# A change to a kernel

A Trainium2 kernel in Tile for eight cores. Each change is traced through the code before it is run; then its result is given, and at the end why.

## The inputs

From the reference program:

~~~python
D_MODEL = 1024
BATCH = 1
SEQ = 512
DEPTH = 2
EPS = 1e-6
HEAD_DIM = 64
MIX_WIDTH = D_MODEL
N_GROUPS = 4
GROUP_WIDTH = MIX_WIDTH // N_GROUPS
POOL_WINDOWS = (2, 4, 8, 16)
POOL_GROUP = GROUP_WIDTH // len(POOL_WINDOWS)
SWA_Q_HEADS = GROUP_WIDTH // HEAD_DIM
SWA_KV_HEADS = 2
SWA_GQA = SWA_Q_HEADS // SWA_KV_HEADS
SWA_WINDOW = 128
SWA_BLOCK = SWA_WINDOW
CONV_WIDTH = 3
DIFF_HEADS = GROUP_WIDTH // HEAD_DIM
DIFF_QK_DIM = HEAD_DIM // 2
DIFF_V_DIM = HEAD_DIM
Q_BLOCK = 128
SPLITS = (GROUP_WIDTH,
          SWA_Q_HEADS * HEAD_DIM, SWA_KV_HEADS * HEAD_DIM, SWA_KV_HEADS * HEAD_DIM,
          GROUP_WIDTH, GROUP_WIDTH, GROUP_WIDTH,
          DIFF_HEADS * 2 * DIFF_QK_DIM, DIFF_HEADS * 2 * DIFF_QK_DIM, DIFF_HEADS * DIFF_V_DIM)
IN_PROJ_WIDTH = sum(SPLITS)
PEER_HEADS = 8
PEER_KEYS = 128
PEER_EXPERTS = PEER_KEYS * PEER_KEYS
PEER_QUERY_DIM = 256
PEER_HALF = PEER_QUERY_DIM // 2
PEER_TOPK = 16
PEER_TOKEN_BLOCK = 128
_drawn_inputs = setup_float32
def setup_float32(seed: int = 0) -> dict:
    key = jax.random.key(0)
    ks = jax.random.split(key, 24)
    nrm = lambda k, shape, scale: jax.random.normal(k, shape, jnp.float32) * scale
    gain = lambda k, shape: 1.0 + 0.02 * jax.random.normal(k, shape, jnp.float32)
    L = DEPTH
    return {
        "x": nrm(ks[0], (BATCH, SEQ, D_MODEL), 1.0),
        "norm1_g": gain(ks[1], (L, D_MODEL)),
        "w_in": nrm(ks[2], (L, D_MODEL, IN_PROJ_WIDTH), D_MODEL ** -0.5),
        "w_pool": nrm(ks[3], (L, len(POOL_WINDOWS), POOL_GROUP, POOL_GROUP), POOL_GROUP ** -0.5),
        "swa_q_norm": gain(ks[4], (L, HEAD_DIM)),
        "swa_k_norm": gain(ks[5], (L, HEAD_DIM)),
        "swa_sinks": nrm(ks[6], (L, SWA_Q_HEADS), 1.0),
        "conv_w": nrm(ks[7], (L, CONV_WIDTH, GROUP_WIDTH), CONV_WIDTH ** -0.5),
        "diff_q_norm": gain(ks[8], (L, DIFF_QK_DIM)),
        "diff_k_norm": gain(ks[9], (L, DIFF_QK_DIM)),
        "lam_q1": nrm(ks[10], (L, DIFF_QK_DIM), 0.1),
        "lam_k1": nrm(ks[11], (L, DIFF_QK_DIM), 0.1),
        "lam_q2": nrm(ks[12], (L, DIFF_QK_DIM), 0.1),
        "lam_k2": nrm(ks[13], (L, DIFF_QK_DIM), 0.1),
        "out_norm_g": gain(ks[14], (L, MIX_WIDTH)),
        "w_out": nrm(ks[15], (L, MIX_WIDTH, D_MODEL), MIX_WIDTH ** -0.5),
        "norm2_g": gain(ks[16], (L, D_MODEL)),
        "w_query": nrm(ks[17], (L, D_MODEL, PEER_HEADS * PEER_QUERY_DIM), D_MODEL ** -0.5),
        "sub_keys": nrm(ks[18], (L, 2, PEER_KEYS, PEER_HALF), PEER_HALF ** -0.5),
        "peer_u": nrm(ks[19], (L, PEER_EXPERTS, D_MODEL), D_MODEL ** -0.5),
        "peer_v": nrm(ks[20], (L, PEER_EXPERTS, D_MODEL), PEER_HEADS ** -0.5),
    }
def setup_float32(seed=0):
    import zlib
    import numpy as np
    out = dict(_drawn_inputs(seed))
    spreads = {}
    factors = {'swa_q_norm': 2.946,
     'swa_k_norm': 2.768,
     'swa_sinks': 8.0,
     'diff_q_norm': 2.854,
     'diff_k_norm': 2.723}
    for name, (base, spread) in spreads.items():
        noise = np.random.default_rng([zlib.crc32(name.encode()), seed]).standard_normal(out[name].shape)
        drawn = base * np.exp(spread * noise) if base else spread * noise
        out[name] = __import__('jax').numpy.asarray(drawn.astype(out[name].dtype))
    for name, factor in factors.items():
        out[name] = (out[name] * factor).astype(out[name].dtype)
    return out
def setup_inputs():
    return {k: jnp.asarray(v).astype(jnp.bfloat16) for k, v in setup_float32(0).items()}
~~~

## The kernel

This version passes the check below. Parts that the changes do not touch are left out, as marked.

~~~python
import math
import numpy as np
import concourse.bass as bass
from concourse import mybir
BF = mybir.dt.bfloat16
F32 = mybir.dt.float32
HF = mybir.dt.float16
U32 = mybir.dt.uint32
OP = mybir.AluOpType
AF = mybir.ActivationFunctionType
AX = mybir.AxisListType
RG = [list(range(8))]
ALL = ("core_a", "core_b", "hbm")
EPS = 1e-6
NEG = -1.0e30
def input_shard_spec():
    return {
        "x": (None, ALL, None),
        "w_query": (None, None, ALL),
        "peer_u": (None, ALL, None),
        "peer_v": (None, ALL, None),
    }
# ... lines 23 to 57 left out
        bs = np.where((dist >= 0) & (dist < 128), -sb * dist, NEG)
        b0 = np.where(j >= 128, bs, NEG)
# ... lines 60 to 69 left out
        per.append(np.concatenate([bs, b0, kd, own, prev], axis=1))
        first.append(own0)
    return shared_arr.astype(np.float32), offs, np.stack(per).astype(np.float32), np.stack(first).astype(np.float16)
CELLS = ((0, 1, 16), (1, 1, 8), (2, 2, 5), (4, 4, 3), (8, 8, 1))
POFF = {"bs": (0, 256), "b0": (256, 256), "kd": (512, 512), "own": (1024, 128), "prev": (1152, 128)}
def kernel(tc, ins, outs):
    nc = tc.nc
    V, S, PE = nc.vector, nc.scalar, nc.tensor
# ... lines 78 to 93 left out
    with tc.tile_pool(name="cst", bufs=1) as cst, \
            tc.tile_pool(name="wk", bufs=1) as wk, \
            tc.tile_pool(name="big", bufs=1) as big, \
            tc.tile_pool(name="psa", bufs=4, space=bass.MemoryType.PSUM) as psa, \
            tc.tile_pool(name="psb", bufs=2, space=bass.MemoryType.PSUM) as psb, \
            tc.manual_schedule():
        def P1(shape, dt=F32):
            return psa.tile(shape, dt, name="p1", tag="p1")
        def P2(shape, dt=F32):
            return psb.tile(shape, dt, name="p2", tag="p2")
        def W(shape, dt, name, bufs=1, tag=None):
            return wk.tile(shape, dt, name=name, tag=tag or name, bufs=bufs)
        def load(out_, in_, eng=None, after=None):
            d = (eng or nc.sync).dma_start(out=out_, in_=in_)
            if after is not None:
                tc.add_manual_dep(d.ins, after.ins.name, mybir.DependencyInfo(mybir.DependencyClass.Sync, mybir.DependencyReason.DATA), reason="paced load")
            return d
        x_nat = wk.tile([64, 1024], BF, name="x_nat", tag="rsnd", bufs=2)
        load(x_nat[:], ins["x"][0])
        sh = cst.tile([128, sh_np.shape[1]], BF, name="sh")
        load(sh[:], sh_d[:])
        def C(k):
            o, n = OFFS[k]
            return sh[:, o:o + n]
        ident = C("ident")
        epsc = cst.tile([128, 1], F32, name="epsc")
        V.memset(epsc[:], EPS)
        g1s, g2s = [], []
        small = [dict(), dict()]
        def load_gain(name, l):
            t = cst.tile([128, 8], BF, name="%s%d_b" % (name, l))
            load(t[:], ins[name][l].rearrange("(c p) -> p c", p=128), S if name == "norm1_g" and l == 0 else None)
            return t
        g1 = [load_gain("norm1_g", 0), None]
        def wi_loads(l):
            t = W([128, 8, 640], BF, "wi")
            src = ins["w_in"][l]
            def sl(j, off):
                return lambda after=None: load(t[:, :, j * 64:j * 64 + 64], src[:, bass.ds(off, 64)].rearrange("(c p) f -> p c f", p=128), after=after)
            return t, [sl(2, kv * 64 + 512), sl(3, uu * 64 + 1792), sl(0, uu * 64 + 256), sl(1, uu * 64 + 1536),
                       sl(7, uu * 64), sl(8, kv * 64 + 640), sl(9, uu * 64 + 2048),
                       sl(4, uu * 64 + 768), sl(5, uu * 64 + 1280), sl(6, uu * 64 + 1024)]
        wi, wl = wi_loads(0)
        for f in wl[:4]:
            f()
        def PC(k):
            o, n = POFF[k]
            return per[:, o:o + n]
        def small_loads(l, eng=None):
            d = {}
            nm = lambda s: "%s%d" % (s, l)
            gq = cst.tile([128, 2], BF, name=nm("gq"))
            V.memset(gq[:], 0.0)
            load(gq[0:64, 0:1], ins["swa_q_norm"][l].unsqueeze(1), eng)
            load(gq[64:96, 0:1], ins["diff_q_norm"][l].unsqueeze(1))
            load(gq[96:128, 0:1], ins["diff_q_norm"][l].unsqueeze(1), eng)
            load(gq[0:64, 1:2], ins["swa_k_norm"][l].unsqueeze(1))
            load(gq[64:96, 1:2], ins["diff_k_norm"][l].unsqueeze(1), eng)
            load(gq[96:128, 1:2], ins["diff_k_norm"][l].unsqueeze(1))
            d["gq"] = gq
            snb = cst.tile([128, 1], BF, name=nm("snb"))
            load(snb[:], ins["swa_sinks"][l][bass.ds(uu, 1)].unsqueeze(0).broadcast_to([128, 1]))
            d["snb"] = snb
            lamv = cst.tile([128, 4, 32], BF, name=nm("lamv"))
            for j, n in enumerate(("lam_q1", "lam_k1", "lam_q2", "lam_k2")):
                load(lamv[:, j, :], ins[n][l].unsqueeze(0).broadcast_to([128, 32]), eng if j % 2 else None)
            d["lamv"] = lamv
            cwb = cst.tile([64, 3], BF, name=nm("cwb"))
            load(cwb[:], ins["conv_w"][l][:, bass.ds(uu * 64, 64)].rearrange("k c -> c k"))
            d["cwb"] = cwb
            wp = cst.tile([64, 64], BF, name=nm("wp"))
            load(wp[:], ins["w_pool"][l][bass.ds(uu, 1)].rearrange("o c d -> c (o d)"))
            d["wp"] = wp
            gyb = cst.tile([128, 2], BF, name=nm("gyb"))
            og = ins["out_norm_g"][l]
            for m in range(4):
                load(gyb[(m % 2) * 64:(m % 2) * 64 + 64, m // 2:m // 2 + 1], og[bass.ds(uu * 64 + m * 256, 64)].unsqueeze(1))
            d["gyb"] = gyb
            skn = cst.tile([128, 2, 128], BF, name=nm("skn"))
            load(skn[:], ins["sub_keys"][l].rearrange("c k h -> k c h"))
            d["skn"] = skn
            return d
        def small_a(l, d):
            nm = lambda s: "%s%d" % (s, l)
            gq = d["gq"]
            g4 = cst.tile([128, 4], F32, name=nm("g4"))
            V.memset(g4[:], 0.0)
            V.tensor_scalar(g4[0:64, 0:1], gq[0:64, 0:1], 64.0 ** -0.5, None, OP.mult)
            V.tensor_scalar(g4[64:96, 1:2], gq[64:96, 0:1], 32.0 ** -0.5, None, OP.mult)
            V.tensor_scalar(g4[96:128, 2:3], gq[96:128, 0:1], 32.0 ** -0.5, None, OP.mult)
            V.tensor_copy(g4[:, 3:4], gq[:, 1:2])
            d["g4"] = g4
            sn = cst.tile([128, 1], F32, name=nm("sn"))
            V.tensor_copy(sn[:], d["snb"][:])
            d["sn"] = sn
        def small_b(l, d):
            nm = lambda s: "%s%d" % (s, l)
            lamv = d["lamv"]
            pr = cst.tile([128, 2, 32], F32, name=nm("lampr"))
            V.tensor_tensor(pr[:], lamv[:, 0::2, :], lamv[:, 1::2, :], OP.mult)
            ls = cst.tile([128, 4], F32, name=nm("lams"))
            V.tensor_reduce(ls[:, 0:2], pr[:], AX.X, OP.add)
            S.activation(ls[:, 2:4], ls[:, 0:2], AF.Exp)
            li = 0.8 - 0.6 * math.exp(-0.3 * l)
            nl = cst.tile([128, 1], F32, name=nm("nlam"))
            V.tensor_tensor(nl[:], ls[:, 3:4], ls[:, 2:3], OP.subtract)
            V.tensor_scalar(nl[:], nl[:], -li, None, OP.add)
            d["nlam"] = nl
            cw = cst.tile([64, 3], F32, name=nm("cw"))
            V.tensor_copy(cw[:], d["cwb"][:])
            dg = cst.tile([64, 3, 64], BF, name=nm("dgw"))
            for k in range(3):
                V.tensor_scalar(dg[:, k, :], ident[0:64, 0:64], cw[:, k:k + 1], None, OP.mult)
            d["dgw"] = dg
        def small_c(l, d):
            nm = lambda s: "%s%d" % (s, l)
            li = 0.8 - 0.6 * math.exp(-0.3 * l)
            gy = cst.tile([128, 2], F32, name=nm("gy"))
            V.tensor_copy(gy[:], d["gyb"][:])
            V.tensor_scalar(gy[64:128, 1:2], d["gyb"][64:128, 1:2], 1.0 - li, None, OP.mult)
            d["gy"] = gy
            ps = P1([128, 2, 128], BF)
            for c in range(2):
                PE.transpose(ps[:, c, :], d["skn"][:, c, :], ident)
            skT = cst.tile([128, 2, 128], BF, name=nm("skT"))
            V.tensor_copy(skT[:], ps[:])
            d["skT"] = skT
        def W2K(name):
            return big.tile([128, 1024], BF, name=name, tag="w2k", bufs=34)
        def wo_loads(l):
            ts, fs = [], []
            for u in range(4):
                for j in range(2):
                    t = W2K("wo")
                    ts.append(t)
                    for h in range(2):
                        r = j * 512 + h * 256 + u * 64
                        fs.append(lambda after=None, t=t, h=h, r=r: load(t[h * 64:h * 64 + 64, :], ins["w_out"][l, r:r + 64, :], after=after))
            return ts, fs
        def load_wq(l, after=None):
            t = W([128, 8, 256], BF, "wq")
            load(t[:], ins["w_query"][l].rearrange("(c p) f -> p c f", p=128), after=after)
            return t
        def load_u(l, k, after=None):
            t = W2K("un")
            load(t[:], ins["peer_u"][l, k * 128:(k + 1) * 128, :], after=after)
            return t
        def load_v(l, k, after=None):
            t = W2K("vt")
            load(t[:], ins["peer_v"][l, k * 128:(k + 1) * 128, :], after=after)
            return t
        def transpose_u(un, k):
            ps = P1([128, 8, 128], BF)
            for c in range(8):
                PE.transpose(ps[:, c, :], un[:, c * 128:(c + 1) * 128], ident)
            t = big.tile([128, 8, 128], BF, name="ut", tag="w2k", bufs=34)
            if k % 2:
                V.tensor_copy(t[:], ps[:])
            else:
                S.copy(t[:], ps[:])
            return t
        def coll(out_, in_, sem_kw=None, **kw):
            with tc.collective(replica_groups=RG, shared_outs=[out_], sems=1) as cc:
                (r,) = cc.sems
                inc = cc.remote_dma_broadcast_einops(out_, in_, remote_sem=r, **kw)
                cc.wait_inc(r, inc, acquire=[out_])
        def rsqrt(dst, src):
            S.activation(dst, src, AF.Ln, bias=epsc[:, 0:1])
            S.activation(dst, dst, AF.Exp, scale=-0.5)
        def warm(n):
            ps = P1([128, 512])
            for _ in range(n):
                PE.matmul(ps[:], lhsT=ident, rhs=sh[:, 0:512], start=True, stop=True)
        def norm_T(x32, g, xa, t0, n):
            sq = W([128, 8, n], BF, "sqn%d" % n)
            S.activation(sq[:], x32[:, :, t0:t0 + n], AF.Square)
            ms = P1([128, n])
            for c in range(8):
                PE.matmul(ms[:], lhsT=C("ones"), rhs=sq[:, c, :], start=(c == 0), stop=(c == 7))
            xg = W([128, 8, n], F32, "xg", bufs=2, tag="rs")
            V.tensor_tensor(xg[:], x32[:, :, t0:t0 + n], g[:].unsqueeze(2).broadcast_to([128, 8, n]), OP.mult)
            rs = W([128, n], F32, "rsn%d" % n)
            rsqrt(rs[:], ms[:])
            xn = W([128, 8, n], HF, "xn%d" % n)
            last = V.tensor_tensor(xn[:], xg[:], rs[:].unsqueeze(1).broadcast_to([128, 8, n]), OP.mult)
            coll(xa[:].rearrange("p c (r t) -> p c r t", r=8)[:, :, :, t0:t0 + n], xn[:], repeat="R p c t -> S p c R t")
            return last
        def new_xa():
            return W([128, 8, 512], HF, "xa")
        xps = P1([128, 8, 64], BF)
        for c in range(8):
            PE.transpose(xps[:, c, :], x_nat[:, c * 128:(c + 1) * 128], ident[0:64, 0:64])
        S.preload_act_table_set("natural_log_exp_and_others")
        x32 = W([128, 8, 64], F32, "x32", bufs=2)
# ... lines 288 to 294 left out
        per = cst.tile([128, per_np.shape[2]], BF, name="per")
        load(per[:], per_d[bass.ds(uu, 1)].rearrange("o p f -> p (o f)"))
        own0 = cst.tile([128, 128], HF, name="own0")
        load(own0[:], first_d[bass.ds(uu, 1)].rearrange("o p f -> p (o f)"))
        sm = small_loads(0, S)
        uns = [load_u(0, k) for k in range(10)]
        wo, wl = wo_loads(0)
        for f in wl:
# ... lines 303 to 307 left out
        tkt = cst.tile([128, 182], U32, name="tkt")
        load(tkt[:], tk_d[:])
        iot = cst.tile([128, 128, 16], BF, name="iot")
        load(iot[:].rearrange("p a b -> p (a b)"), io_d[:])
        zt = cst.tile([128, 16], BF, name="zt")
        V.memset(zt[:], 0.0)
        for l in range(2):
            uts = {}
            def turn(*ks):
                for k in ks:
                    uts[k] = transpose_u(uns[k], k)
            small_a(l, sm)
            if l == 1:
                turn(0, 1, 2)
                small_b(l, sm)
                small_c(l, sm)
                turn(3, 4, 5, 6)
            def proj(c0, m):
                ps = P1([m, 512])
                for c in range(8):
                    last = PE.matmul(ps[:], lhsT=wi[:, c, c0:c0 + m], rhs=xa[:, c, :], start=(c == 0), stop=(c == 7))
                return ps, last
            def sqr(ps):
                sq = W([128, 512], BF, "sq2", bufs=2)
                S.activation(sq[:], ps, AF.Square)
                return sq
            def stat(sq, blk):
                ms = P1([128, 512])
                PE.matmul(ms[:], lhsT=C(blk), rhs=sq[:], start=True, stop=True)
                rs = W([128, 512], F32, "rs", bufs=2)
                rsqrt(rs[:], ms[:])
                return rs
            vt = W([128, 4, 192], HF, "vtok")
            def vproj(n):
                ps = P1([128, 192])
                for c in range(8):
                    PE.matmul(ps[:], lhsT=xa[:, c, n * 128:(n + 1) * 128], rhs=wi[:, c, 448:640], start=(c == 0), stop=(c == 7))
                (V.tensor_copy if n == 0 else S.copy)(vt[:, n, :], ps[:])
            kps, ki = proj(128, 128)
            if l == 1:
                uns += [load_u(1, k, ki) for k in range(10, 16)]
            ksq = sqr(kps[:])
            qps, _ = proj(0, 128)
            qsq = sqr(qps[:])
            krs = stat(ksq, "blkq")
            vproj(0)
            qrs = stat(qsq, "blkq")
            kn = W([128, 512], HF, "kn")
            V.scalar_tensor_tensor(kn[:], kps[:], sm["g4"][:, 3:4], krs[:], OP.mult, OP.mult)
            qn = []
            for j in range(3):
                t = W([128, 512], HF, "qn%d" % j)
                V.scalar_tensor_tensor(t[:], qps[:], sm["g4"][:, j:j + 1], qrs[:], OP.mult, OP.mult)
                qn.append(t)
            vproj(1)
            sps = P2([128, 4, 256])
            for n in range(4):
                PE.matmul(sps[:, n, :], lhsT=ident, rhs=PC("b0" if n == 0 else "bs"), start=True, stop=False)
                k0 = 0 if n == 0 else (n - 1) * 128
                PE.matmul(sps[:, n, 128 if n == 0 else 0:256], lhsT=qn[0][:, n * 128:(n + 1) * 128], rhs=kn[:, k0:(n + 1) * 128], start=False, stop=True)
            mx = W([128, 4], F32, "mx")
            V.tensor_reduce(mx[:], sps[:], AX.X, OP.max)
            nm = W([128, 4], F32, "nm")
            V.tensor_scalar(nm[:], mx[:], sm["sn"][:, 0:1], -1.0, OP.max, OP.mult)
            pb = W([128, 4, 256], HF, "pb", tag="ob")
            se = W([128, 4], F32, "se")
            es = W([128, 4], F32, "es")
            S.activation(es[:], nm[:], AF.Exp, bias=sm["sn"][:, 0:1])
            for n in range(4):
                S.activation(pb[:, n, :], sps[:, n, :], AF.Exp, bias=nm[:, n:n + 1], accum_out=se[:, n:n + 1])
            dws = [None] * 4
            def diff_scores(n):
                nk = (n + 1) * 128
                dps = P1([128, 2, 256]) if n < 2 else P2([128, 2, 512])
                for m in range(2):
                    PE.matmul(dps[:, m, 0:nk], lhsT=C("sel2"), rhs=PC("kd")[:, 0:nk], start=True, stop=False)
                    PE.matmul(dps[:, m, nk - 128:nk], lhsT=ident, rhs=C("tri"), start=False, stop=False)
                    PE.matmul(dps[:, m, 0:nk], lhsT=qn[1 + m][:, n * 128:(n + 1) * 128], rhs=kn[:, 0:nk], start=False, stop=True)
                dm = W([128, 2], F32, "dm", bufs=4)
                V.tensor_reduce(dm[:], dps[:, :, 0:nk], AX.X, OP.max, negate=True)
                pd = W([128, 2, 512], HF, "pd", bufs=4, tag="wr")
                sd = W([128, 2], F32, "sd", bufs=4)
                for m in range(2):
                    S.activation(pd[:, m, 0:nk], dps[:, m, 0:nk], AF.Exp, bias=dm[:, m:m + 1], accum_out=sd[:, m:m + 1])
                dws[n] = (pd, sd)
            def diff_diag(n):
                pd, sd = dws[n]
                rd = W([128, 2], F32, "rd", bufs=4)
                V.reciprocal(rd[:], sd[:])
                V.tensor_tensor(rd[:, 1:2], rd[:, 1:2], sm["nlam"][:], OP.mult)
                dd = W([128, 2, 128], HF, "dd", bufs=4)
                for m in range(2):
                    V.tensor_scalar(dd[:, m, :], ident, rd[:, m:m + 1], None, OP.mult)
                dws[n] = (pd, dd)
            diff_scores(0)
            diff_scores(1)
            diff_scores(3)
            vproj(2)
            vproj(3)
            if l == 0:
                small_b(l, sm)
            hc, _ = proj(256, 128)
            cs = W([64, 512], F32, "cs", bufs=2, tag="ai")
            S.copy(cs[:], hc[64:128, :])
            zc = W([64, 514], HF, "zc")
            bps, _ = proj(384, 64)
            bs = W([64, 512], F32, "bsb", bufs=2, tag="ai")
            S.copy(bs[:], bps[:])
            V.tensor_tensor(es[:], es[:], se[:], OP.add)
            V.reciprocal(es[:], es[:])
            db = W([128, 4, 128], HF, "db")
            for n in range(4):
                V.tensor_scalar(db[:, n, :], ident, es[:, n:n + 1], None, OP.mult)
            diff_scores(2)
            V.memset(zc[:, 0:2], 0.0)
            V.tensor_tensor(zc[:, 2:514], hc[0:64, :], cs[:], OP.mult)
            dps2 = P1([64, 512])
            for n in range(4):
                PE.matmul(dps2[:, n * 128:(n + 1) * 128], lhsT=vt[:, n, 0:64], rhs=own0[:] if n == 0 else PC("own"), start=True, stop=(n == 0))
                if n:
                    PE.matmul(dps2[:, n * 128:(n + 1) * 128], lhsT=vt[:, n - 1, 0:64], rhs=PC("prev"), start=False, stop=True)
            dpl = W([64, 512], HF, "dpl")
            S.copy(dpl[:], dps2[:])
            wtb = W([128, 4, 2, 128], HF, "wtb", tag="ws")
            tps = P2([128, 4, 2, 128])
            for n in range(4):
                for j in range(2):
                    PE.matmul(tps[:, n, j, :], lhsT=pb[:, n, j * 128:(j + 1) * 128], rhs=db[:, n, :], start=True, stop=True)
            diff_diag(0)
            diff_diag(1)
            V.tensor_copy(wtb[:, 0:2], tps[:, 0:2])
            S.copy(wtb[:, 2:4], tps[:, 2:4])
            diff_diag(3)
            diff_diag(2)
            y0 = P1([128, 512])
            PE.matmul(y0[0:64, :], lhsT=sm["wp"][:], rhs=dpl[:], start=True, stop=True)
            y1 = P1([128, 512])
            for k in range(3):
                PE.matmul(y1[0:64, :], lhsT=sm["dgw"][:, k, :], rhs=zc[:, k:k + 512], start=(k == 0), stop=(k == 2))
            wds = {}
            def diff_tr(n):
                pd, dd = dws[n]
                tp = P1([128, 4, 128])
                for kb in range(n + 1):
                    for m in range(2):
                        PE.matmul(tp[:, kb, :], lhsT=pd[:, m, kb * 128:(kb + 1) * 128], rhs=dd[:, m, :], start=(m == 0), stop=(m == 1))
                wd = W([128, 4, 128], HF, "wd", bufs=2)
                (V.tensor_copy if n % 2 else S.copy)(wd[:, 0:n + 1, :], tp[:, 0:n + 1, :])
                wds[n] = wd
            def diff_pv(n):
                for kb in range(n + 1):
                    PE.matmul(y1[64:128, n * 128:(n + 1) * 128], lhsT=vt[:, kb, 128:192], rhs=wds[n][:, kb, :], start=(kb == 0), stop=(kb == n))
            ysb = W([128, 2, 512], F32, "ysb", tag="oa")
            yn = W([128, 8, 2, 64], HF, "yn", bufs=2, tag="rr")
            def ystat(j, c0, c1):
                sq = W([128, 512], BF, "sq2", bufs=2)
                S.activation(sq[:, c0:c1], ysb[:, j, c0:c1], AF.Square)
                ms = P1([128, 512])
                PE.matmul(ms[:, c0:c1], lhsT=C("blk6"), rhs=sq[:, c0:c1], start=True, stop=True)
                rs = W([128, 512], F32, "rs", bufs=2)
                rsqrt(rs[:, c0:c1], ms[:, c0:c1])
                V.scalar_tensor_tensor(yn[:, c0 // 64:c1 // 64, j, :], ysb[:, j, c0:c1].rearrange("p (s t) -> p s t", t=64), sm["gy"][:, j:j + 1],
                                       rs[:, c0:c1].rearrange("p (s t) -> p s t", t=64), OP.mult, OP.mult)
            diff_tr(0)
            diff_tr(1)
            for n in range(4):
                js = (1,) if n == 0 else (0, 1)
                for j in js:
                    PE.matmul(y0[64:128, n * 128:(n + 1) * 128], lhsT=vt[:, n - 1 + j, 64:128], rhs=wtb[:, n, j, :], start=(j == js[0]), stop=(j == 1))
            if l == 0:
                small_c(l, sm)
            V.tensor_copy(ysb[:, 0, :], y0[:])
            diff_pv(0)
            diff_pv(1)
            diff_tr(3)
            V.tensor_tensor(ysb[0:64, 1, :], y1[0:64, :], bs[:], OP.mult)
            diff_tr(2)
            V.tensor_copy(ysb[64:128, 1, 0:256], y1[64:128, 0:256])
            ystat(0, 0, 512)
            diff_pv(3)
            diff_pv(2)
            V.tensor_copy(ysb[64:128, 1, 256:512], y1[64:128, 256:512])
            ystat(1, 0, 256)
            ystat(1, 256, 512)
            yr = W([128, 8, 128], HF, "yr", bufs=2, tag="rr")
            coll(yr[:], yn[:].rearrange("p s j t -> p s (j t)"), rearrange="R p S f -> S p R f")
            turn(*((0, 1, 2, 3) if l == 0 else (7, 8, 9, 10)))
            ops = P1([128, 8, 64])
            for c in range(8):
                for u in range(4):
                    for j in range(2):
                        PE.matmul(ops[:, c, :], lhsT=wo[u * 2 + j][:, c * 128:(c + 1) * 128], rhs=yr[:, 2 * u, j * 64:(j + 1) * 64],
                                  start=(u == 0 and j == 0), stop=(u == 3 and j == 1))
            xm = W([128, 8, 64], F32, "xm")
            V.tensor_tensor(xm[:], ops[:], x32[:], OP.add)
            xa = new_xa()
            norm_T(xm, g2[l], xa, 0, 64)
            turn(*(range(4, 12) if l == 0 else range(11, 16)))
            if l == 0:
                warm(2)
            else:
                xmh = W([128, 8, 64], BF, "xmh", tag="qn0")
                V.tensor_copy(xmh[:], xm[:])
                xml = W([128, 8, 64], BF, "xml", tag="qn1")
                V.tensor_tensor(xml[:], xm[:], xmh[:], OP.subtract)
                xrp = P2([128, 8, 128])
                for c in range(8):
                    PE.matmul(xrp[0:64, c, :], lhsT=xmh[:, c, :], rhs=ident, start=True, stop=True)
                for c in range(8):
                    PE.matmul(xrp[64:128, c, :], lhsT=xml[:, c, :], rhs=ident, start=True, stop=True)
                xr = W([128, 1024], BF, "xr", tag="rs", bufs=2)
                V.tensor_copy(xr[:], xrp[:].rearrange("p c d -> p (c d)"))
                warm(2)
            S.preload_act_table(AF.Gelu)
            qT = W([128, 2, 4, 8, 16], HF, "qT")
            for c2 in range(2):
                ps = P1([128, 512])
                for c in range(8):
                    PE.matmul(ps[:], lhsT=wq[:, c, c2 * 128:(c2 + 1) * 128], rhs=xa[:, c, :], start=(c == 0), stop=(c == 7))
                (S.copy if c2 == 0 else V.tensor_copy)(qT[:, c2].rearrange("p i r t -> p r i t"), ps[:].rearrange("p (r i t) -> p r i t", r=8, i=4))
            gl = W([128, 16, 8, 4, 16], BF, "gl")
            vts = []
            if l == 0:
                wi, wl = wi_loads(1)
            def hidden(k):
                ps = P1([128, 512])
                for c in range(8):
                    last = PE.matmul(ps[:], lhsT=uts[k][:, c, :], rhs=xa[:, c, :], start=(c == 0), stop=(c == 7))
                vts.append(load_v(l, k, last))
                if l == 0 and k < 10:
                    wl[k](last)
                S.activation(gl[:, k].rearrange("p r i t -> p (r i t)"), ps[:], AF.Gelu)
            hidden(0)
            sk = P2([128, 4, 2, 128])
            for i in range(4):
                for c2 in range(2):
                    PE.matmul(sk[:, i, c2, :], lhsT=qT[:, c2, i].rearrange("p r t -> p (r t)"), rhs=sm["skT"][:, c2, :], start=True, stop=True)
            ske = W([128, 8, 128], F32, "ske", tag="oa")
            v16 = W([128, 2, 4, 16], F32, "v16")
            tmp = W([128, 128], F32, "tkt1", bufs=2)
            for i in range(4):
                V.scalar_tensor_tensor(ske[:, 2 * i:2 * i + 2].bitcast(U32), sk[:, i].bitcast(U32), 0xFFFFFF80,
                                       tkt[:, 0:128].unsqueeze(1).broadcast_to([128, 2, 128]), OP.bitwise_and, OP.bitwise_or)
                for c2 in range(2):
                    src = ske[:, 2 * i + c2, :]
                    V.max(v16[:, c2, i, 0:8], src)
                    tmp = W([128, 128], F32, "tkt1", bufs=2)
                    V.match_replace(tmp[:], v16[:, c2, i, 0:8], src, -3.0e38)
                    V.max(v16[:, c2, i, 8:16], tmp[:])
            for k in range(1, 6):
                hidden(k)
                if l == 0 and k < 5:
                    turn(11 + k)
            ixi = W([128, 2, 4, 16], U32, "ixi")
            V.tensor_scalar(ixi[:], v16[:].bitcast(U32), 127, None, OP.bitwise_and)
            ixf = W([128, 8, 16], BF, "ixf")
            V.tensor_copy(ixf[:], ixi[:].rearrange("p c g k -> p (c g) k"))
            ixw = W([128, 8, 16, 16], BF, "ixw", bufs=2, tag="ai")
            S.copy(ixw[:], ixf[:].unsqueeze(3).broadcast_to([128, 8, 16, 16]))
            cd = W([128, 4, 54], F32, "cd")
            o = 0
            for a0, na, nb_ in CELLS:
                V.tensor_tensor(cd[:, :, o:o + na * nb_].rearrange("p g (a b) -> p g a b", a=na),
                                v16[:, 0, :, a0:a0 + na].unsqueeze(3).broadcast_to([128, 4, na, nb_]),
                                v16[:, 1, :, 0:nb_].unsqueeze(2).broadcast_to([128, 4, na, nb_]), OP.add)
                o += na * nb_
            V.scalar_tensor_tensor(cd[:].bitcast(U32), cd[:].bitcast(U32), 0xFFFFFF00,
                                   tkt[:, 128:182].unsqueeze(1).broadcast_to([128, 4, 54]), OP.bitwise_and, OP.bitwise_or)
            bv = W([128, 4, 16], F32, "bv")
            for i in range(4):
                V.max(bv[:, i, 0:8], cd[:, i, :])
                tmp = W([128, 54], F32, "tkt2", bufs=2)
                V.match_replace(tmp[:], bv[:, i, 0:8], cd[:, i, :], -3.0e38)
                V.max(bv[:, i, 8:16], tmp[:])
            ab = W([128, 2, 4, 16], U32, "ab")
            V.tensor_scalar(ab[:, 0], bv[:].bitcast(U32), 4, 15, OP.logical_shift_right, OP.bitwise_and)
# ... lines 584 to 589 left out
            S.activation(th[:], yv[:], AF.Tanh, scale=0.5)
            eq = W([128, 8, 16, 16], BF, "eq", bufs=2, tag="ai")
            V.tensor_tensor(eq[:], C("iot16").rearrange("p (x k) -> p x k", x=16).unsqueeze(1).broadcast_to([128, 8, 16, 16]),
                            abf[:].unsqueeze(2).broadcast_to([128, 8, 16, 16]), OP.is_equal)
            V.tensor_tensor(eq[:], eq[:], ixw[:], OP.mult)
            pay = W([128, 3, 4, 16], BF, "pay")
            for h in (8, 4, 2):
                V.tensor_tensor(eq[:, :, 0:h], eq[:, :, 0:h], eq[:, :, h:2 * h], OP.add)
            V.tensor_tensor(pay[:, 0:2].rearrange("p c g k -> p (c g) k"), eq[:, :, 0], eq[:, :, 1], OP.add)
            dn = W([128, 4, 16], F32, "dn")
            V.tensor_scalar(dn[:], th[:], -1.0, 1.0, OP.mult, OP.add)
            V.reciprocal(dn[:], dn[:])
            ge = W([128, 4, 16], F32, "ge")
# ... lines 603 to 620 left out
            def onehots(i):
                oa = W([128, 128, 16], BF, "oa")
                ob = W([128, 128, 16], BF, "ob")
                V.tensor_tensor(oa[:], iot[:], sl[:, 0, i].unsqueeze(1).broadcast_to([128, 128, 16]), OP.is_equal)
                V.tensor_tensor(ob[:], iot[:], sl[:, 1, i].unsqueeze(1).broadcast_to([128, 128, 16]), OP.is_equal)
                V.tensor_tensor(ob[:], ob[:], sl[:, 2, i].unsqueeze(1).broadcast_to([128, 128, 16]), OP.mult)
                oab[i] = (oa, ob)
            wrs = {}
            def spread(i):
                oa, ob = oab[i]
                ws = W([128, 8, 16, 16], BF, "ws")
                for q4 in range(4):
                    wp_ = P1([128, 4, 128])
                    for t4 in range(4):
                        t = q4 * 4 + t4
                        PE.matmul(wp_[:, t4, :], lhsT=ob[:, :, t], rhs=oa[:, :, t], start=True, stop=True)
                    S.copy(ws[:, :, :, q4 * 4:q4 * 4 + 4].rearrange("p s l t -> p t s l"), wp_[:].rearrange("p t (s l) -> p t s l", s=8))
                wr = W([128, 8, 16, 16], BF, "wr", bufs=4)
                coll(wr[:].rearrange("p r l t -> p r (l t)"), ws[:].rearrange("p s l t -> p s (l t)"), rearrange="R p S f -> S p R f")
                wrs[i] = wr
            ais = {}
            def gated(i):
                ai = W([128, 16, 8, 16], BF, "ai", bufs=2)
                for h in range(2):
                    V.tensor_tensor(ai[:, h * 8:h * 8 + 8], gl[:, h * 8:h * 8 + 8, :, i, :],
                                    wrs[i][:, :, h * 8:h * 8 + 8, :].rearrange("p r l t -> p l r t"), OP.mult)
                ais[i] = ai
# ... lines 648 to 724 left out
            def hook0():
                spread(2)
                gated(1)
                S.preload_act_table_set("natural_log_exp_and_others")
                onehots(3)
# ... lines 730 to 747 left out
~~~

## The check

Each version is built for the chip and then run in the instruction-level simulator with its race detector on. The run must end, and the outputs must be finite and agree with the reference within bounds. A version can fail by a data race, a semaphore race, a deadlock, NaN or inf, wrong values, a read of memory that it has not written, or a refusal by the build. The simulator fills memory that was never written with NaN and refuses most reads of bytes that still belong to an earlier tile. Tile gives a tile its slot at its first write; tiles of one tag take their slots in the order in which the code first writes them, while other ready work may be reordered; a deadlock over slots is found when the kernel is built. The race detector takes semaphore waits and drains, with what follows from them, as order. Queue order serves between TensorE's matmuls and transposes, except in the row-tile case below; on another engine it does not order a compute instruction's write after an earlier compute instruction's read, whatever the distance. It also counts as data races, when nothing orders them, two engines on one PSUM bank and 32-partition quadrant, reads included; two matmuls from different row tiles of one tiling mode into one bank and quadrant; and two Pool instructions in which different Q7 cores both read or both write the same 16 partitions, the cores being counted from each operand's start partition. A wait on an engine's compute instruction covers its earlier compute instructions. Most reads of SBUF or PSUM bytes last written under another tensor's name are refused, padding included.

## Change 1, to the kernel above

~~~diff
--- before.py
+++ after.py
@@ -133,24 +133,27 @@
             return t, [sl(2, kv * 64 + 512), sl(3, uu * 64 + 1792), sl(0, uu * 64 + 256), sl(1, uu * 64 + 1536),
                        sl(7, uu * 64), sl(8, kv * 64 + 640), sl(9, uu * 64 + 2048),
                        sl(4, uu * 64 + 768), sl(5, uu * 64 + 1280), sl(6, uu * 64 + 1024)]
+        def gq_loads(l, eng=None):
+            gq = cst.tile([128, 2], BF, name="gq%d" % l)
+            V.memset(gq[:], 0.0)
+            load(gq[0:64, 0:1], ins["swa_q_norm"][l].unsqueeze(1), eng)
+            load(gq[64:96, 0:1], ins["diff_q_norm"][l].unsqueeze(1), eng)
+            load(gq[96:128, 0:1], ins["diff_q_norm"][l].unsqueeze(1), eng)
+            load(gq[0:64, 1:2], ins["swa_k_norm"][l].unsqueeze(1), eng)
+            load(gq[64:96, 1:2], ins["diff_k_norm"][l].unsqueeze(1), eng)
+            load(gq[96:128, 1:2], ins["diff_k_norm"][l].unsqueeze(1), eng)
+            return gq
+        gq0 = gq_loads(0, S)
         wi, wl = wi_loads(0)
         for f in wl[:4]:
             f()
         def PC(k):
             o, n = POFF[k]
             return per[:, o:o + n]
-        def small_loads(l, eng=None):
+        def small_loads(l, eng=None, gq=None):
             d = {}
             nm = lambda s: "%s%d" % (s, l)
-            gq = cst.tile([128, 2], BF, name=nm("gq"))
-            V.memset(gq[:], 0.0)
-            load(gq[0:64, 0:1], ins["swa_q_norm"][l].unsqueeze(1), eng)
-            load(gq[64:96, 0:1], ins["diff_q_norm"][l].unsqueeze(1))
-            load(gq[96:128, 0:1], ins["diff_q_norm"][l].unsqueeze(1), eng)
-            load(gq[0:64, 1:2], ins["swa_k_norm"][l].unsqueeze(1))
-            load(gq[64:96, 1:2], ins["diff_k_norm"][l].unsqueeze(1), eng)
-            load(gq[96:128, 1:2], ins["diff_k_norm"][l].unsqueeze(1))
-            d["gq"] = gq
+            d["gq"] = gq or gq_loads(l)
             snb = cst.tile([128, 1], BF, name=nm("snb"))
             load(snb[:], ins["swa_sinks"][l][bass.ds(uu, 1)].unsqueeze(0).broadcast_to([128, 1]))
             d["snb"] = snb
@@ -176,12 +179,10 @@
         def small_a(l, d):
             nm = lambda s: "%s%d" % (s, l)
             gq = d["gq"]
-            g4 = cst.tile([128, 4], F32, name=nm("g4"))
-            V.memset(g4[:], 0.0)
+            g4 = cst.tile([128, 2], F32, name=nm("g4"))
             V.tensor_scalar(g4[0:64, 0:1], gq[0:64, 0:1], 64.0 ** -0.5, None, OP.mult)
-            V.tensor_scalar(g4[64:96, 1:2], gq[64:96, 0:1], 32.0 ** -0.5, None, OP.mult)
-            V.tensor_scalar(g4[96:128, 2:3], gq[96:128, 0:1], 32.0 ** -0.5, None, OP.mult)
-            V.tensor_copy(g4[:, 3:4], gq[:, 1:2])
+            V.tensor_scalar(g4[64:128, 0:1], gq[64:128, 0:1], 32.0 ** -0.5, None, OP.mult)
+            V.tensor_copy(g4[:, 1:2], gq[:, 1:2])
             d["g4"] = g4
             sn = cst.tile([128, 1], F32, name=nm("sn"))
             V.tensor_copy(sn[:], d["snb"][:])
@@ -296,7 +297,7 @@
         load(per[:], per_d[bass.ds(uu, 1)].rearrange("o p f -> p (o f)"))
         own0 = cst.tile([128, 128], HF, name="own0")
         load(own0[:], first_d[bass.ds(uu, 1)].rearrange("o p f -> p (o f)"))
-        sm = small_loads(0, S)
+        sm = small_loads(0, S, gq0)
         uns = [load_u(0, k) for k in range(10)]
         wo, wl = wo_loads(0)
         for f in wl:
@@ -321,7 +322,7 @@
                 turn(0, 1, 2)
                 small_b(l, sm)
                 small_c(l, sm)
-                turn(3, 4, 5, 6)
+                turn(3, 4)
             def proj(c0, m):
                 ps = P1([m, 512])
                 for c in range(8):
@@ -331,50 +332,32 @@
                 sq = W([128, 512], BF, "sq2", bufs=2)
                 S.activation(sq[:], ps, AF.Square)
                 return sq
-            def stat(sq, blk):
-                ms = P1([128, 512])
-                PE.matmul(ms[:], lhsT=C(blk), rhs=sq[:], start=True, stop=True)
-                rs = W([128, 512], F32, "rs", bufs=2)
-                rsqrt(rs[:], ms[:])
-                return rs
             vt = W([128, 4, 192], HF, "vtok")
             def vproj(n):
                 ps = P1([128, 192])
                 for c in range(8):
                     PE.matmul(ps[:], lhsT=xa[:, c, n * 128:(n + 1) * 128], rhs=wi[:, c, 448:640], start=(c == 0), stop=(c == 7))
-                (V.tensor_copy if n == 0 else S.copy)(vt[:, n, :], ps[:])
+                V.tensor_copy(vt[:, n, :], ps[:])
             kps, ki = proj(128, 128)
             if l == 1:
                 uns += [load_u(1, k, ki) for k in range(10, 16)]
             ksq = sqr(kps[:])
             qps, _ = proj(0, 128)
             qsq = sqr(qps[:])
-            krs = stat(ksq, "blkq")
+            msp = P2([128, 2, 512])
+            def stat(sq, j):
+                PE.matmul(msp[:, j, :], lhsT=C("blkq"), rhs=sq[:], start=True, stop=True)
+                rs = W([128, 512], F32, "rs", bufs=2)
+                rsqrt(rs[:], msp[:, j, :])
+                return rs
+            krs = stat(ksq, 0)
             vproj(0)
-            qrs = stat(qsq, "blkq")
+            qrs = stat(qsq, 1)
             kn = W([128, 512], HF, "kn")
-            V.scalar_tensor_tensor(kn[:], kps[:], sm["g4"][:, 3:4], krs[:], OP.mult, OP.mult)
-            qn = []
-            for j in range(3):
-                t = W([128, 512], HF, "qn%d" % j)
-                V.scalar_tensor_tensor(t[:], qps[:], sm["g4"][:, j:j + 1], qrs[:], OP.mult, OP.mult)
-                qn.append(t)
+            V.scalar_tensor_tensor(kn[:], kps[:], sm["g4"][:, 1:2], krs[:], OP.mult, OP.mult)
+            qn = W([128, 512], HF, "qn0")
+            V.scalar_tensor_tensor(qn[:], qps[:], sm["g4"][:, 0:1], qrs[:], OP.mult, OP.mult)
             vproj(1)
-            sps = P2([128, 4, 256])
-            for n in range(4):
-                PE.matmul(sps[:, n, :], lhsT=ident, rhs=PC("b0" if n == 0 else "bs"), start=True, stop=False)
-                k0 = 0 if n == 0 else (n - 1) * 128
-                PE.matmul(sps[:, n, 128 if n == 0 else 0:256], lhsT=qn[0][:, n * 128:(n + 1) * 128], rhs=kn[:, k0:(n + 1) * 128], start=False, stop=True)
-            mx = W([128, 4], F32, "mx")
-            V.tensor_reduce(mx[:], sps[:], AX.X, OP.max)
-            nm = W([128, 4], F32, "nm")
-            V.tensor_scalar(nm[:], mx[:], sm["sn"][:, 0:1], -1.0, OP.max, OP.mult)
-            pb = W([128, 4, 256], HF, "pb", tag="ob")
-            se = W([128, 4], F32, "se")
-            es = W([128, 4], F32, "es")
-            S.activation(es[:], nm[:], AF.Exp, bias=sm["sn"][:, 0:1])
-            for n in range(4):
-                S.activation(pb[:, n, :], sps[:, n, :], AF.Exp, bias=nm[:, n:n + 1], accum_out=se[:, n:n + 1])
             dws = [None] * 4
             def diff_scores(n):
                 nk = (n + 1) * 128
@@ -382,7 +365,8 @@
                 for m in range(2):
                     PE.matmul(dps[:, m, 0:nk], lhsT=C("sel2"), rhs=PC("kd")[:, 0:nk], start=True, stop=False)
                     PE.matmul(dps[:, m, nk - 128:nk], lhsT=ident, rhs=C("tri"), start=False, stop=False)
-                    PE.matmul(dps[:, m, 0:nk], lhsT=qn[1 + m][:, n * 128:(n + 1) * 128], rhs=kn[:, 0:nk], start=False, stop=True)
+                    r = slice(64 + m * 32, 96 + m * 32)
+                    PE.matmul(dps[:, m, 0:nk], lhsT=qn[r, n * 128:(n + 1) * 128], rhs=kn[r, 0:nk], start=False, stop=True)
                 dm = W([128, 2], F32, "dm", bufs=4)
                 V.tensor_reduce(dm[:], dps[:, :, 0:nk], AX.X, OP.max, negate=True)
                 pd = W([128, 2, 512], HF, "pd", bufs=4, tag="wr")
@@ -400,44 +384,60 @@
                     V.tensor_scalar(dd[:, m, :], ident, rd[:, m:m + 1], None, OP.mult)
                 dws[n] = (pd, dd)
             diff_scores(0)
+            sps = P2([128, 4, 256])
+            for n in range(4):
+                PE.matmul(sps[:, n, :], lhsT=ident, rhs=PC("b0" if n == 0 else "bs"), start=True, stop=False)
+                k0 = 0 if n == 0 else (n - 1) * 128
+                PE.matmul(sps[:, n, 128 if n == 0 else 0:256], lhsT=qn[0:64, n * 128:(n + 1) * 128], rhs=kn[0:64, k0:(n + 1) * 128], start=False, stop=True)
+            mx = W([128, 4], F32, "mx")
+            nm = W([128, 4], F32, "nm")
+            pb = W([128, 4, 256], HF, "pb", tag="ob")
+            se = W([128, 4], F32, "se")
+            es = W([128, 4], F32, "es")
+            for h in (0, 2):
+                V.tensor_reduce(mx[:, h:h + 2], sps[:, h:h + 2], AX.X, OP.max)
+                V.tensor_scalar(nm[:, h:h + 2], mx[:, h:h + 2], sm["sn"][:, 0:1], -1.0, OP.max, OP.mult)
+                for n in (h, h + 1):
+                    S.activation(pb[:, n, :], sps[:, n, :], AF.Exp, bias=nm[:, n:n + 1], accum_out=se[:, n:n + 1])
+            S.activation(es[:], nm[:], AF.Exp, bias=sm["sn"][:, 0:1])
             diff_scores(1)
             diff_scores(3)
             vproj(2)
             vproj(3)
-            if l == 0:
-                small_b(l, sm)
-            hc, _ = proj(256, 128)
-            cs = W([64, 512], F32, "cs", bufs=2, tag="ai")
-            S.copy(cs[:], hc[64:128, :])
-            zc = W([64, 514], HF, "zc")
-            bps, _ = proj(384, 64)
-            bs = W([64, 512], F32, "bsb", bufs=2, tag="ai")
-            S.copy(bs[:], bps[:])
             V.tensor_tensor(es[:], es[:], se[:], OP.add)
             V.reciprocal(es[:], es[:])
             db = W([128, 4, 128], HF, "db")
             for n in range(4):
                 V.tensor_scalar(db[:, n, :], ident, es[:, n:n + 1], None, OP.mult)
+            hc, _ = proj(256, 128)
+            cs = W([64, 512], F32, "cs", bufs=2, tag="ai")
+            S.copy(cs[:], hc[64:128, :])
             diff_scores(2)
-            V.memset(zc[:, 0:2], 0.0)
-            V.tensor_tensor(zc[:, 2:514], hc[0:64, :], cs[:], OP.mult)
             dps2 = P1([64, 512])
             for n in range(4):
                 PE.matmul(dps2[:, n * 128:(n + 1) * 128], lhsT=vt[:, n, 0:64], rhs=own0[:] if n == 0 else PC("own"), start=True, stop=(n == 0))
                 if n:
                     PE.matmul(dps2[:, n * 128:(n + 1) * 128], lhsT=vt[:, n - 1, 0:64], rhs=PC("prev"), start=False, stop=True)
+            if l == 0:
+                small_b(l, sm)
+            zc = W([64, 514], HF, "zc")
+            V.memset(zc[:, 0:2], 0.0)
+            V.tensor_tensor(zc[:, 2:514], hc[0:64, :], cs[:], OP.mult)
             dpl = W([64, 512], HF, "dpl")
-            S.copy(dpl[:], dps2[:])
+            V.tensor_copy(dpl[:], dps2[:])
             wtb = W([128, 4, 2, 128], HF, "wtb", tag="ws")
             tps = P2([128, 4, 2, 128])
             for n in range(4):
                 for j in range(2):
                     PE.matmul(tps[:, n, j, :], lhsT=pb[:, n, j * 128:(j + 1) * 128], rhs=db[:, n, :], start=True, stop=True)
+            bps, _ = proj(384, 64)
             diff_diag(0)
             diff_diag(1)
+            diff_diag(3)
             V.tensor_copy(wtb[:, 0:2], tps[:, 0:2])
             S.copy(wtb[:, 2:4], tps[:, 2:4])
-            diff_diag(3)
+            bs = W([64, 512], F32, "bsb", bufs=2, tag="ai")
+            S.copy(bs[:], bps[:])
             diff_diag(2)
             y0 = P1([128, 512])
             PE.matmul(y0[0:64, :], lhsT=sm["wp"][:], rhs=dpl[:], start=True, stop=True)
@@ -459,9 +459,7 @@
                     PE.matmul(y1[64:128, n * 128:(n + 1) * 128], lhsT=vt[:, kb, 128:192], rhs=wds[n][:, kb, :], start=(kb == 0), stop=(kb == n))
             ysb = W([128, 2, 512], F32, "ysb", tag="oa")
             yn = W([128, 8, 2, 64], HF, "yn", bufs=2, tag="rr")
-            def ystat(j, c0, c1):
-                sq = W([128, 512], BF, "sq2", bufs=2)
-                S.activation(sq[:, c0:c1], ysb[:, j, c0:c1], AF.Square)
+            def ystat(j, c0, c1, sq):
                 ms = P1([128, 512])
                 PE.matmul(ms[:, c0:c1], lhsT=C("blk6"), rhs=sq[:, c0:c1], start=True, stop=True)
                 rs = W([128, 512], F32, "rs", bufs=2)
@@ -476,22 +474,27 @@
                     PE.matmul(y0[64:128, n * 128:(n + 1) * 128], lhsT=vt[:, n - 1 + j, 64:128], rhs=wtb[:, n, j, :], start=(j == js[0]), stop=(j == 1))
             if l == 0:
                 small_c(l, sm)
+            diff_tr(3)
+            diff_tr(2)
             V.tensor_copy(ysb[:, 0, :], y0[:])
+            V.tensor_tensor(ysb[0:64, 1, :], y1[0:64, :], bs[:], OP.mult)
+            sq0 = W([128, 512], BF, "sq2", bufs=2)
+            S.activation(sq0[:], y0[:], AF.Square)
             diff_pv(0)
             diff_pv(1)
-            diff_tr(3)
-            V.tensor_tensor(ysb[0:64, 1, :], y1[0:64, :], bs[:], OP.mult)
-            diff_tr(2)
-            V.tensor_copy(ysb[64:128, 1, 0:256], y1[64:128, 0:256])
-            ystat(0, 0, 512)
             diff_pv(3)
             diff_pv(2)
-            V.tensor_copy(ysb[64:128, 1, 256:512], y1[64:128, 256:512])
-            ystat(1, 0, 256)
-            ystat(1, 256, 512)
+            sq1 = W([128, 512], BF, "sq2", bufs=2)
+            S.activation(sq1[0:64, :], ysb[0:64, 1, :], AF.Square)
+            for h in range(2):
+                S.activation(sq1[64:128, h * 256:h * 256 + 256], y1[64:128, h * 256:h * 256 + 256], AF.Square)
+                V.tensor_copy(ysb[64:128, 1, h * 256:h * 256 + 256], y1[64:128, h * 256:h * 256 + 256])
+                if h == 0:
+                    ystat(0, 0, 512, sq0)
+                ystat(1, h * 256, h * 256 + 256, sq1)
             yr = W([128, 8, 128], HF, "yr", bufs=2, tag="rr")
             coll(yr[:], yn[:].rearrange("p s j t -> p s (j t)"), rearrange="R p S f -> S p R f")
-            turn(*((0, 1, 2, 3) if l == 0 else (7, 8, 9, 10)))
+            turn(*((0, 1, 2, 3) if l == 0 else (5, 6, 7, 8)))
             ops = P1([128, 8, 64])
             for c in range(8):
                 for u in range(4):
@@ -502,7 +505,7 @@
             V.tensor_tensor(xm[:], ops[:], x32[:], OP.add)
             xa = new_xa()
             norm_T(xm, g2[l], xa, 0, 64)
-            turn(*(range(4, 12) if l == 0 else range(11, 16)))
+            turn(*(range(4, 12) if l == 0 else range(9, 14)))
             if l == 0:
                 warm(2)
             else:
@@ -556,8 +559,8 @@
                     V.max(v16[:, c2, i, 8:16], tmp[:])
             for k in range(1, 6):
                 hidden(k)
-                if l == 0 and k < 5:
-                    turn(11 + k)
+                if k < (5 if l == 0 else 3):
+                    turn((11 if l == 0 else 13) + k)
             ixi = W([128, 2, 4, 16], U32, "ixi")
             V.tensor_scalar(ixi[:], v16[:].bitcast(U32), 127, None, OP.bitwise_and)
             ixf = W([128, 8, 16], BF, "ixf")
~~~

### Trace

1. The hunks, in order.
- `gq_loads`: makes tile `gq%d`, a memset plus six loads. `gq0` is issued early on the ScalarE queue.
- `small_loads` takes `gq`.
- `small_a`: `g4` shrinks from [128, 4] to [128, 2] and loses its memset.
- `turn(3, 4, 5, 6)` becomes `turn(3, 4)`.
- `stat` writes a P2 tile `msp`. `vproj` copies on VectorE only. `qn` becomes one tile, tag `qn0`.
- `diff_scores`: the contraction uses rows 64-95 and 96-127.
- `sps` moves after `diff_scores(0)` and uses rows 0-63, with its softmax in halves.
- `small_b`, `zc`, `bps`, `bs` and `db` move. `dpl` is copied by VectorE.
- `ystat` takes `sq`. `diff_tr(3)` and `diff_tr(2)` move ahead of `diff_pv(0)`.
- The layer-1 `turn` lists shift.

2. `gq` and `g4`. The loads cover rows 0:64, 64:96 and 96:128 of both columns, after a memset under the same tile name. `g4[:, 0:1]` is written by rows 0:64 and 64:128, and `g4[:, 1:2]` by the copy. Every byte read later as `g4[:, 0:1]` or `g4[:, 1:2]` therefore has a writer, and dropping the memset leaves no hole.

3. Does one `qn` give the old values? Previously `qn[0]` was zero outside rows 0-63, `qn[1]` outside 64-95 and `qn[2]` outside 96-127. Contracting only those rows gives the same sums: `r` is 64:96 for m=0 and 96:128 for m=1. The scales 64^-0.5 and 32^-0.5 stay on the right rows. The Trainium skill's TensorE page admits row starts of 0, 32, 64 and 96, so both starts are legal there.

4. Row tiles in one bank. For n < 2, `dps = P1([128, 2, 256])` is 2048 bytes, one bank, so the tile at row 64 (m=0) and the tile at row 96 (m=1) write one bank and the same quadrants. Between them stand the m=1 `sel2` and `tri` matmuls, which contract 128 rows, a different tiling mode. If queue order across those full-array matmuls counts, then row 64, full, row 96 is a chain. If the detector compares the two row tiles directly, it is a race. For n = 2 and 3 each m has its own bank. The question stays open for n = 0 and 1. In `sps` only row start 0 is used besides full matmuls, so no pair arises there.

5. P2, two slots. The order of first writes is `msp`, `sps`, dps(3), dps(2), `tps`. dps(3) takes `msp`'s slot after both rsqrt reads, dps(2) takes `sps`'s after the four Exp reads, and `tps` takes dps(3)'s. Every release precedes the need in the text. `sps` puts n=0,1 in one bank and n=2,3 in the next, so the halves h=0 and h=2 split on a bank edge, and `es` reads `nm` after both halves are written.

6. P1, four slots, early part: `kps`, `qps`, vproj(0), vproj(1), dps(0) after `kn`, dps(1) after `qn`, vproj(2), vproj(3), `hc`, `dps2`, `bps`, `y0`, `y1`. `hc` is read by `cs` and `zc` before `y1`. `bps` is read by `bs` before diff_tr(1) must find a slot. No wait here points forward.

7. Tag `wd`. The line `wd = W([128, 4, 128], HF, "wd", bufs=2)` is not in the diff, so two slots remain. The old sequence was tr(0), tr(1), pv(0), pv(1), tr(3), tr(2), pv(3), pv(2): the third `wd` came after the readers of the first two. The new sequence is tr(0), tr(1), then tr(3), tr(2), then pv(0), pv(1).
- tr(0): ScalarE writes wd(0), slot 0.
- tr(1): VectorE writes wd(1), slot 1.
- tr(3): VectorE's `V.tensor_copy` is the first write of a third `wd`. Slot 0 is released only after wd(0)'s last reader, `diff_pv(0)`, which now comes later.
- tr(2): ScalarE's `S.copy` needs slot 1, whose reader is `diff_pv(1)`, also later.

8. Can `diff_pv(0)` run while VectorE stands at the tr(3) copy? TensorE can pass the tr(3) and tr(2) matmuls: with `y0` and `y1` held, two P1 slots serve tp(3) and tp(2) once wd(0), wd(1) and `small_c`'s copy are done. It then reaches `diff_pv(0)`, which writes `y1[64:128, ...]`. Earlier in the text VectorE now has `V.tensor_tensor(ysb[0:64, 1, :], y1[0:64, :], bs[:], OP.mult)`, which reads the same bank of the same tile. Accesses of two engines to one bank of one tensor are serialised in text order, so the write waits for that read. The read stands behind the tr(3) copy on VectorE, whose queue is strictly FIFO by the Trainium skill's PSUM page. The chain is: wd(3) copy waits for `diff_pv(0)`; `diff_pv(0)` waits for the `y1` product; the product is queued behind the wd(3) copy. In the text's order this is a cycle, in both layers.

9. Can reordering break it? The `y1` product depends only on `y1`'s convolution matmuls, `bs` and `ysb`, so a scheduler that lifts it above the blocked copy lets `diff_pv(0)` run. The kernel is built under `tc.manual_schedule()`, which reads as keeping the written order. The passing text also has the readers of the first two `wd` ahead of the third `wd` writer. Dependence alone is thus acyclic, but the written order is not. If quadrants rather than banks were tracked for `y1`, the product would not bind, yet a scheduler walking the text in order would still meet the third `wd` with no slot free.

10. The rest of the tail. `sq0` is fully written from `y0`. `sq1` gets rows 0:64 from `ysb`, and rows 64:128 half by half before the matching `ystat`. Both engines read `y1`, and the bank rule serialises them. `ysb` rows 64:128 are copied before `ystat(1, ...)` reads them. Each read has its writer.

11. Turns in layer 1: 0-2, 3-4, 5-8, 9-13, then k=1 gives 14 and k=2 gives 15. That is all sixteen, each before its `hidden(k)` as far as the printed calls go. Tag `qn1` is now first written by `xml`, and nothing else printed reads it. Tag `w2k` trades each `un` for a `ut` as before, with two trades moved later. The left-out lines do not bear on `wd`.

12. Forecast. The row-tile pair of step 4 is possible, but it is separated by full-array matmuls. The `wd` order of steps 7 to 9 would be met first, since a slot deadlock is found at build time: two slots, a third first write ahead of the readers that free them, and a `y1` read trapped behind it. It is expected to fail as a deadlock, with the doubt resting on how freely ready work may overtake under `tc.manual_schedule()`.

Verdict before the run: it deadlocks (chance of passing: 20 in 100).

### Result

The version deadlocked.

~~~text
concourse.bass_interp.DeadlockException: Deadlock detected!
Tile wd_575 (needed by I-576, InstTensorCopy from kernel.py::455) is waiting for a slot of tag 'wd' (without tag= or offset=, a tile's tag is its name) of pool 'wk' (bufs=2); all of that tag's slots are held by wd_542, wd_549.
If the tiles on a line above must be live at the same time, raise bufs= for their tag or give some of them another tag.
Core 0, ins I-585, InstTensorCopy from kernel.py::455 deadlocked waiting for instruction I-576, InstTensorCopy from kernel.py::455 to start in instruction I-585
Core 0, ins I-586, InstTensorCopy from kernel.py::479 deadlocked waiting for instruction I-576, InstTensorCopy from kernel.py::455 to start in instruction I-586
Core 0, ins I-587, InstTensorTensor from kernel.py::480 deadlocked waiting for instruction I-586, InstTensorCopy from kernel.py::479 to start in instruction I-587
Core 0, ins I-589, InstActivation from kernel.py::482 deadlocked waiting for instruction I-586, InstTensorCopy from kernel.py::479 to complete in instruction I-589
Core 0, ins I-589, InstActivation from kernel.py::482 deadlocked waiting for instruction I-585, InstTensorCopy from kernel.py::455 to start in instruction I-589
Core 0, ins I-590, InstMatmult from kernel.py::459 deadlocked waiting for instruction I-587, InstTensorTensor from kernel.py::480 to complete in instruction I-590
Core 0, ins I-591, InstMatmult from kernel.py::459 deadlocked waiting for instruction I-587, InstTensorTensor from kernel.py::480 to complete in instruction I-591
Core 0, ins I-591, InstMatmult from kernel.py::459 deadlocked waiting for instruction I-590, InstMatmult from kernel.py::459 to start in instruction I-591
Core 0, ins I-592, InstMatmult from kernel.py::459 deadlocked waiting for instruction I-591, Ins
~~~

## Trying a fix

Steps 7 and 8 found this fault: `wd_575` is the tr(3) tile, `wd_542` and `wd_549` hold both slots, and I-576, I-586, I-587, I-590 close the VectorE and `y1` cycle. `kn` and `qn` are dead after `diff_scores(2)`, so their equal-sized slots can serve.

~~~diff
--- before.py
+++ after.py
@@ -452,5 +452,5 @@
                     for m in range(2):
                         PE.matmul(tp[:, kb, :], lhsT=pd[:, m, kb * 128:(kb + 1) * 128], rhs=dd[:, m, :], start=(m == 0), stop=(m == 1))
-                wd = W([128, 4, 128], HF, "wd", bufs=2)
+                wd = W([128, 4, 128], HF, "wd", bufs=2 if n < 2 else 1, tag=("wd", "wd", "qn0", "kn")[n])
                 (V.tensor_copy if n % 2 else S.copy)(wd[:, 0:n + 1, :], tp[:, 0:n + 1, :])
                 wds[n] = wd
~~~

The tr(3) and tr(2) copies now wait only for the last reads of `kn` and `qn`, in `diff_scores(2)`, far ahead in the text, so the `y1` product and then `diff_pv(0)` can run. All these tiles are 1024 bytes per partition, so no space is added, and `xmh` follows `diff_pv(2)`. The main remaining risk is step 4's row-tile pair for n below 2, which the deadlock may have hidden. Chance of passing: 77 in 100.

The patched version failed with a data race.

~~~text
concourse.bass_interp.WorkerRaceCondition: Worker process crashed during simulation: 1 (exit code 1), 2 (exit code 1), 3 (exit code 1), 4 (exit code 1), 5 (exit code 1), 6 (exit code 1), 7 (exit code 1), 8 (exit code 1)
Worker 1 raised bass_rust.PsumBankConflict: PSUM bank conflict (core 0): PE WRITE(p1_344) and the earlier PE WRITE(p1_344) both use PSUM bank 3, partitions 0-31, and nothing orders them: the earlier instruction is PE instruction #132 and engine PE is only synchronized with PE instructions through #110. PSUM collision: two Tensor Engine matmuls from different row tiles (stationary operands at SBUF partitions 64 and 96, tiling mode 32x128) write the same PSUM bank quadrant (partitions 0-127 and 0-127) without ordering. The PE array runs different row tiles of one tiling mode concurrently; on trn [cut]
[cut]
~~~

### A second try, on top of the first

The slot deadlock no longer shows; a race it hid does, the pair that step 4 left open. The printed part of the cut message names one tile, `p1_344`, in PSUM bank 3, written by matmuls with stationary operands at partitions 64 and 96, mode 32x128; PE instruction #132 is the earlier, and order reaches only #110. In `diff_scores`, n below 2 takes `P1([128, 2, 256])`: 2 x 256 x 4 = 2048 bytes, one bank for both m. The change's `qn[r, ...]` with `kn[r, ...]` made those contractions row tiles, and the race detector does not take the full-array `sel2` and `tri` matmuls between them as order. A repair must put the two m in different banks. `P2([128, 2, 512])`, already used for n = 2 and 3, does so and keeps the single reduce. `sps` uses only row start 0.

~~~diff
--- before.py
+++ after.py
@@ -362,5 +362,5 @@
             def diff_scores(n):
                 nk = (n + 1) * 128
-                dps = P1([128, 2, 256]) if n < 2 else P2([128, 2, 512])
+                dps = P2([128, 2, 512])
                 for m in range(2):
                     PE.matmul(dps[:, m, 0:nk], lhsT=C("sel2"), rhs=PC("kd")[:, 0:nk], start=True, stop=False)
~~~

Row start 64 now always writes the first bank of its tile and row start 96 the second, so the pair never meets. The two P2 slots serve `msp`, dps(0), `sps`, dps(1), dps(3), dps(2), `tps` in turn; each predecessor's last reader stands ahead of the new first write, so no cycle is expected, and P1 only loses claimants. PSUM size is unchanged. Wrong values or another race hidden so far remain possible. Chance of passing: 85 in 100.

The patched version passed the check.

The run confirms both patches together; the bank patch was not run without the tag patch, and the patched version was not run on a chip. The patch cures both faults and keeps the change's order. In exchange, `diff_scores(0)` and `diff_scores(1)` now share the two P2 slots with `msp` and `sps`. The second try says that a repair must put the two m in different banks, which is too strict: contracting all 128 rows with zero-padded operands, as before the change, or a real order between the two row tiles would also keep the rule.

## Why change 1 failed

The rule that decides the first fault, from the message: a tile waits for its first write while all `bufs` slots of its tag are held. Before the change, `diff_pv(0)` and `diff_pv(1)` stood ahead of `diff_tr(3)` and `diff_tr(2)`, so two slots sufficed. After it, the tr(3) copy waits for `diff_pv(0)` to free a slot, `diff_pv(0)` waits for the `y1` product, and that product is queued behind the copy on VectorE.

The second fault falls under the check's rule on row tiles, which the Trainium skill's PSUM page supports: two matmuls from different row tiles of one tiling mode may not write one bank and quadrant without order, and TensorE's queue order does not serve between them. The run shows that the race detector does not take full-array matmuls standing between the two as that order either. Before the change the zero-padded `qn` tiles contracted all 128 rows, so both m used the full array and no row-tile pair existed.

On a chip. The build stops while the instructions are being ordered, so no program exists and nothing reaches a chip.

The trace in hindsight. The forecast was right; steps 7 and 8 decided it. Step 8 took the bank-wide wait of `diff_pv` on the `y1` read from the Tile rules, and the message confirms it. Step 9's doubts, whether ready work would be lifted past the copy and whether the product binds, are settled: it was not lifted, and the product binds. Step 11 miscounts: six turns of layer 1 come later than before (5, 6, 9, 10, 14 and 15), two at each of three places, not two in all; it also rests partly on left-out lines. Step 4's question is settled as well: row tiles 64 and 96 in one bank are a race, which the deadlock hid, since the build stopped first. The first try's run reported it, and the patched version, with the two m in different banks, passed.

To carry over. When a change moves a tile's next first write above the reads that free its slot, count the live tiles of that tag against `bufs`, and check whether an instruction those reads wait for is queued behind the blocked write on the same engine. When a change narrows a contraction to some rows, check that matmuls from different row tiles of one tiling mode do not write one bank and quadrant, unless something beyond TensorE's queue order stands between them.
